# A change to a kernel

A Trainium2 kernel in raw Bass. Each change is traced through the code before it is run; then its result is given, and at the end why.

## The inputs

From the reference program:

~~~python
D_MODEL = 1024
BATCH = 1
SEQ = 512
DEPTH = 2
N_MIXERS = 2
N_A_LAYERS = (DEPTH + 1) // 2
N_B_LAYERS = DEPTH // 2
D_FF = 2816
CHUNK = 128
A_INNER = D_MODEL
A_GROUPS = 8
A_GROUP_DIM = A_INNER // A_GROUPS
B_HEADS = 16
B_HEAD_DIM = D_MODEL // B_HEADS
Q_BLOCK = 128
RMS_EPS = 1e-6
LN_EPS = 1e-5
kernel_name = "hybrid_gmlp_stickbreak_macaron"
_drawn_inputs = setup_inputs
def setup_inputs(seed: int = 0) -> dict:
    key = jax.random.key(seed)
    ks = jax.random.split(key, 16)
    f32 = jnp.float32
    def dense(k, shape, fan_in):
        return jax.random.normal(k, shape, f32) * (fan_in ** -0.5)
    x = jax.random.normal(ks[0], (BATCH, SEQ, D_MODEL), f32)
    norm_pre = 1.0 + 0.05 * jax.random.normal(ks[1], (DEPTH, 3, D_MODEL), f32)
    norm_post = 1.0 + 0.05 * jax.random.normal(ks[2], (DEPTH, 3, D_MODEL), f32)
    ffn_w_gate = dense(ks[3], (DEPTH, 2, D_MODEL, D_FF), D_MODEL)
    ffn_w_up = dense(ks[4], (DEPTH, 2, D_MODEL, D_FF), D_MODEL)
    ffn_w_down = dense(ks[5], (DEPTH, 2, D_FF, D_MODEL), D_FF)
    a_w_in = dense(ks[6], (N_A_LAYERS, D_MODEL, 2 * A_INNER), D_MODEL)
    a_ln_g = 1.0 + 0.05 * jax.random.normal(ks[7], (N_A_LAYERS, A_INNER), f32)
    a_w_s = dense(ks[8], (N_A_LAYERS, A_GROUPS, CHUNK, CHUNK), CHUNK)
    a_b_s = 1.0 + 0.1 * jax.random.normal(ks[9], (N_A_LAYERS, A_GROUPS, CHUNK), f32)
    a_w_out = dense(ks[10], (N_A_LAYERS, A_INNER, D_MODEL), A_INNER)
    b_w_qkv = dense(ks[11], (N_B_LAYERS, D_MODEL, 3 * D_MODEL), D_MODEL)
    b_w_o = dense(ks[12], (N_B_LAYERS, D_MODEL, D_MODEL), D_MODEL)
    return {"x": x, "norm_pre": norm_pre, "norm_post": norm_post,
            "ffn_w_gate": ffn_w_gate, "ffn_w_up": ffn_w_up, "ffn_w_down": ffn_w_down,
            "a_w_in": a_w_in, "a_ln_g": a_ln_g, "a_w_s": a_w_s, "a_b_s": a_b_s,
            "a_w_out": a_w_out, "b_w_qkv": b_w_qkv, "b_w_o": b_w_o}
def setup_inputs(seed=0):
    import zlib
    import numpy as np
    out = dict(_drawn_inputs(seed))
    spreads = {}
    factors = {}
    for name, (base, spread) in spreads.items():
        noise = np.random.default_rng([zlib.crc32(name.encode()), seed]).standard_normal(out[name].shape)
        drawn = base * np.exp(spread * noise) if base else spread * noise
        out[name] = __import__('jax').numpy.asarray(drawn.astype(out[name].dtype))
    for name, factor in factors.items():
        out[name] = (out[name] * factor).astype(out[name].dtype)
    return out
~~~

## The kernel

This version passes the check below. Parts that the changes do not touch are left out, as marked.

~~~python
from contextlib import ExitStack
import concourse.bass as bass
from concourse import mybir
from concourse.alu_op_type import AluOpType as ALU
ACT = mybir.ActivationFunctionType
F32 = mybir.dt.float32
F32R = mybir.dt.float32r
BF16 = mybir.dt.bfloat16
P = 128
DM = 1024
KC = DM // P
T = 512
TT = T // P
# ... lines 14 to 17 left out
RMS_EPS = 1e-6
# ... lines 19 to 21 left out
QSCALE = HD ** -0.5
MASKED = -1e30
BQ = [0, 128, 256, 256]
BOFF = [0, 512, 896, 1152]
# ... lines 26 to 28 left out
SUBS = [("ffn", 0, 0), ("gmlp", 0, 0), ("ffn", 0, 1), ("ffn", 1, 0), ("attn", 0, 0), ("ffn", 1, 1)]
# ... lines 30 to 32 left out
NSUB = len(SUBS)
EARLY = 4
LAG = 3
HALF = [slice(0, T // 2), slice(T // 2, T)]
A, B = 0, 1
def build(nc, x, norm_pre, norm_post, w_gate, w_up, w_down, a_w_in, a_ln_g, a_w_s, a_b_s, a_w_out,
          b_w_qkv, b_w_o, out):
    ctx = ExitStack()
    with ctx:
# ... lines 42 to 50 left out
        def sb(name, shape, dt=F32):
            return place(name, shape, dt)[0]
# ... lines 53 to 59 left out
        sqa = sb("sqa", [P, T])
        sqb_at = cursor[0]
        sqb = sb("sqb", [P, T])
        diag = sb("diag", [P, TT, P])
        rbc = sb("rbc", [P, T])
        ident = sb("ident", [P, P])
        ones = sb("ones", [P, P])
        neg_tri = sb("neg_tri", [P, P], F32R)
        neg_ones = sb("neg_ones", [P, P], F32R)
        ident_bf = sb("ident_bf", [P, P], BF16)
# ... lines 70 to 78 stand in the diff
        sq, after_sq = place("sq", [P, KC, T], at=after_m)
        t1, a1 = place("t1", [P, 2, T], at=region)
# ... lines 81 to 98 left out
        o_hi, a1 = place("o_hi", [P, KC, T], F32R, at=a1)
        o_lo, a1 = place("o_lo", [P, KC, T], F32R, at=a1)
# ... lines 101 to 110 left out
        o_tok, _ = place("o_tok", [P, TT, DM], at=after_m)
        assert max(end_ffn, end_attn) <= nc.sbuf_usable_end, (end_ffn, end_attn, nc.sbuf_usable_end)
        psum = ctx.enter_context(nc.psum_tensor("psum", [P, 8 * T], F32))
        bank = [psum[:, i * T:(i + 1) * T] for i in range(8)]
        def sem(name):
            return ctx.enter_context(nc.semaphore(name))
        def halves(name):
            return [sem(name + "_a"), sem(name + "_b")]
# ... lines 119 to 130 left out
        acc_done = halves("acc_done")
        m_evac = halves("m_evac")
        msq_ready = halves("msq_ready")
        msum_ready = halves("msum_ready")
        mtotal_ready = halves("mtotal_ready")
# ... lines 136 to 141 stand in the diff
        xlo_ready = halves("xlo_ready")
        hsq_ready = sem("hsq_ready")
# ... lines 144 to 155 stand in the diff
        hid_hi_ready = sem("hid_hi_ready")
        hid_lo_ready = sem("hid_lo_ready")
# ... lines 158 to 188 left out
        o_ready = sem("o_ready")
# ... lines 190 to 197 stand in the diff
        def gain(pre, s, d):
            _, layer, j = SUBS[s]
            j = {"ffn": 2 * j, "gmlp": 1, "attn": 1}[SUBS[s][0]]
            at = (0 if pre else 6 * KC) + (layer if SUBS[s][0] != "attn" else 1) * 3 * KC + j * KC + d
            return gcol[:, at:at + 1]
        def ffn_index(s):
            return sum(k == "ffn" for k, _, _ in SUBS[:s])
        def wait_out(eng, s, d, half):
# ... lines 206 to 213 left out
                eng.wait_ge(acc_done[A], KC * cut_before + 2 * attn_before + d + 1)
            elif d < KC - 1:
# ... lines 216 to 224 stand in the diff
        def _(sp):
            sp.dma_start(g_rows[0:48, :], norm_pre.rearrange("l j (c p) -> (l j c) p", p=P)).then_inc(g_loaded, 16)
            sp.dma_start(g_rows[48:96, :], norm_post.rearrange("l j (c p) -> (l j c) p", p=P)).then_inc(g_loaded, 16)
            sp.dma_start(g_rows[96:104, :], a_ln_g.rearrange("l (c p) -> (l c) p", p=P)).then_inc(g_loaded, 16)
            def load_x(half):
                for tt in (2 * half, 2 * half + 1):
                    sp.dma_start(x_in[:, tt, :], x[0, tt * P:(tt + 1) * P, :]).then_inc(x_loaded[half], 16)
            load_x(A)
            def load(n, par, src, view):
                if not (isinstance(n, int) and n < 2):
                    sp.wait_ge(lo_ready, n - 1)
                sp.dma_start(view(raw[:, par, :]), src).then_inc(raw_loaded[par], 16)
# ... lines 237 to 242 left out
            for s, (kind, layer, j) in enumerate(SUBS):
# ... lines 244 to 266 left out
                if kind == "gmlp":
# ... lines 268 to 272 left out
                    sp.wait_ge(w_used, n0 + 2)
                    sp.wait_ge(rbc_ready, s + 1)
                    sp.dma_start(ws_raw[:, :, :], a_w_s[0].rearrange("g t s -> t g s")).then_inc(gm_loaded, 16)
# ... lines 276 to 281 left out
                else:
# ... lines 283 to 292 left out
                    with sp.Fori(0, KC // 2) as i:
# ... lines 294 to 296 left out
                with sp.Fori(0, KC // 2) as i:
# ... lines 298 to 305 stand in the diff
        def _(pool):
            pool.memset(ident[:, :], 0.0).then_inc(const_ready, 1)
            pool.memset(ones[:, :], 1.0).then_inc(const_ready, 1)
            pool.memset(eps_col[:, 0:1], RMS_EPS).then_inc(const_ready, 1)
            pool.memset(eps_col[:, 1:2], LN_EPS).then_inc(const_ready, 1)
# ... lines 311 to 320 left out
            def pre_sums(s):
                pool.wait_ge(hsq_ready, 8 * s + 3)
                pool.tensor_tensor(sqa[:, :], m[:, 0, :], m[:, 2, :], ALU.add).then_inc(hsum_even, 1)
                for i, d in enumerate((4, 6)):
                    pool.wait_ge(hsq_ready, 8 * s + d + 1)
                    pool.wait_ge(hsum_even, 3 * s + i + 1)
                    pool.tensor_tensor(sqa[:, :], sqa[:, :], m[:, d, :], ALU.add).then_inc(hsum_even, 1)
            def post(s):
                for half in (A, B):
                    hs = HALF[half]
                    for i, d in enumerate(range(1, 5)):
                        pool.wait_ge(msq_ready[half], 8 * s + d + 1)
                        if d > 1:
                            pool.wait_ge(msum_ready[half], 4 * s + i)
                        pool.tensor_tensor(sqa[:, hs], sqa[:, hs] if d > 1 else sq[:, 0, hs], sq[:, d, hs],
                                           ALU.add).then_inc(msum_ready[half], 1)
                for half in (A, B):
                    hs = HALF[half]
                    for d in range(own_adds(s), KC):
                        pool.wait_ge(applied[half], 8 * s + d + 1)
                        pool.tensor_tensor(h[:, d, hs], h[:, d, hs], m[:, d, hs], ALU.add).then_inc(h_ready[half], 1)
            for s, (kind, _, _) in enumerate(SUBS):
# ... lines 343 to 347 left out
                if kind == "attn":
# ... lines 349 to 354 left out
                    def stage_v(p):
                        pool.tensor_copy(diag[:, :, :], vt[:, :, bass.ds(p * P, P)]).then_inc(vp_copied, 1)
                        pool.wait_ge(vp_copied, p + 1)
                        pool.tensor_tensor(vp_hi[:, :, :], diag[:, :, :],
                                           ones[:, :].rearrange("p (a n) -> p a n", a=1).broadcast_to([P, TT, P]),
                                           ALU.mult).then_inc(vp_ready, 1)
# ... lines 361 to 377 left out
        def _(act):
# ... lines 379 to 381 left out
            def split_unit(pair, par, c):
# ... lines 383 to 385 left out
                act.activation(w_hi[:, 2 * par + c, :], raw[:, c, :], ACT.Copy).then_inc(hi_ready, 1)
            def pre_hi(s, d, half):
                act.wait_ge(h_ready[half], 8 * s + d + 1)
                act.activation(xn_hi[:, d, HALF[half]], h[:, d, HALF[half]], ACT.Copy,
                               scale=gain(True, s, d)).then_inc(xhi_ready[half], 1)
            def pre_squares(s):
                for d in range(KC):
# ... lines 393 to 404 stand in the diff
                    act.wait_ge(m_evac[A], 8 * s + d + 1)
                elif SUBS[s][0] == "attn" and d < KC - 2:
                    act.wait_ge(m_evac[B], d + 1)
                else:
                    src = bank[d][:, HALF[B]]
                act.activation(sq[:, d, HALF[half]], src, ACT.Square).then_inc(msq_ready[half], 1)
            def out_b(s, d):
                wait_out(act, s, d, B)
# ... lines 413 to 425 stand in the diff
                for d in range(KC - 2 if SUBS[s][0] == "attn" else 0, KC):
                    out_square(s, d, A)
            def boundary(s):
                last = s == NSUB
                t = s - 1
                first = KC - 2 if SUBS[t][0] == "attn" else 0
# ... lines 432 to 456 left out
            def start():
# ... lines 458 to 460 left out
                for j in range(KC // 2):
                    act.wait_ge(x_turned[B], j + 1)
                    act.activation(h[:, 2 * j:2 * j + 2, HALF[B]],
                                   bank[XBANK[B][j]][:, :].rearrange("p (c t) -> p c t", c=2),
                                   ACT.Copy).then_inc(h_ready[B], 2)
# ... lines 466 to 473 left out
            for s, (kind, _, _) in enumerate(SUBS):
# ... lines 475 to 480 left out
                if kind == "ffn":
                    q0 = NF * ffn_index(s)
                    def hidden(f, c, pair):
# ... lines 484 to 490 left out
                        act.activation(hid_hi[:, bass.ds(f, 1), :], yf[:, c:c + 1, :], ACT.Copy).then_inc(hid_hi_ready, 1)
# ... lines 492 to 496 left out
                    last = s == NSUB - 1
# ... lines 498 to 501 left out
                        split(b + NF + 10, b % 2)
# ... lines 503 to 509 stand in the diff
                                           accum_out=vst[:, 4 * c + tt:4 * c + tt + 1]).then_inc(v_ready, 1)
# ... lines 511 to 524 left out
                    for tt in range(TT):
                        if tt:
                            act.wait_ge(ln_sq, tt)
                        act.activation(vsq[:, :], v[:, tt, :], ACT.Square, bias=vst[:, 12 + tt:13 + tt],
                                       accum_out=vst[:, 16 + tt:17 + tt]).then_inc(ln_sq, 1)
                    act.wait_ge(ln_sq, TT)
                    act.activation(vst[:, 20:24], vst[:, 16:20], ACT.Sqrt, bias=eps_col[:, 1:2],
                                   scale=1.0 / DM).then_inc(ln_std, 1)
                    act.preload_act_table(ACT.Gelu)
                    act.wait_ge(ws_turned, 1)
                    for q in range(2):
                        act.activation(wsT[:, 4 * q:4 * q + 4, :], bank[4 + q][:, :].rearrange("p (g t) -> p g t", g=4),
                                       ACT.Copy).then_inc(ws_ready, 1)
                    def y_high(g):
                        act.wait_ge(ym_ready, g + 1)
                        act.activation(y_hi[:, g, :], yt[:, g % 2, :], ACT.Copy).then_inc(yhi_ready, 1)
# ... lines 541 to 549 left out
                    split(b + 11, (b + 11) % 2)
                    split(b + 12, b % 2)
# ... lines 552 to 558 stand in the diff
                    def qk_high(p, par, c):
                        act.wait_ge(qy_ready, 2 * p + c + 1)
                        act.activation(qk_hi[:, par, c, :], qy[:, c, :], ACT.Copy,
                                       scale=QSCALE if c == 0 else 1.0).then_inc(qk_hi_ready, 1)
                    def keep_exp(n, e):
# ... lines 564 to 569 left out
                        act.activation(e_t[:, e, :], e_t[:, e, :], ACT.Exp, scale=-1.0).then_inc(e_step, 1)
                    def keep_ln(n, e):
                        act.wait_ge(e_step, 4 * n + 3)
                        act.activation(e_t[:, e, :], e_t[:, e, :], ACT.Ln, bias=ones[:, 0:1]).then_inc(e_step, 1)
# ... lines 574 to 577 left out
                    def head_out(n, p, e):
                        act.wait_ge(o_ready, n + 1)
                        rows = slice(HD * e, HD * e + HD)
                        act.activation(o_hi[rows, bass.ds(p, 1), :], bank[6][rows, :].rearrange("p (a n) -> p a n", a=1),
                                       ACT.Copy).then_inc(ohi_ready, 1)
# ... lines 583 to 615 left out
                    def squares(d):
# ... lines 617 to 620 left out
                    squares(1)
                    split(b + 15, (b + 15) % 2)
                    for d in range(2, 5):
                        squares(d)
                    split_unit(b + 16, b % 2, 0)
                    squares(5)
# ... lines 627 to 635 stand in the diff
                dve.wait_ge(hi_ready, 2 * pair + c + 1)
                dve.tensor_tensor(w_lo[:, 2 * par + c, :], raw[:, c, :], w_hi[:, 2 * par + c, :].bitcast(F32),
# ... lines 638 to 641 left out
            def pre_lo(s, d, half):
                hs = HALF[half]
                dve.wait_ge(xhi_ready[half], 8 * s + d + 1)
# ... lines 645 to 650 stand in the diff
                for i, d in enumerate((5, 7)):
                    dve.wait_ge(hsq_ready, 8 * s + d + 1)
                    dve.wait_ge(hsum_odd, 3 * s + i + 1)
# ... lines 654 to 667 stand in the diff
                if SUBS[s][0] == "attn" and d < EARLY:
                    dve.wait_ge(part_ready, EARLY)
                    dve.tensor_tensor(m[:, d, hs], bank[d][:, hs], part[:, d, hs], ALU.add).then_inc(m_evac[half], 1)
                else:
                    dve.tensor_copy(m[:, d, hs], bank[d][:, hs]).then_inc(m_evac[half], 1)
            def post(s):
                for d in range(KC - 2 if SUBS[s][0] == "attn" else 0, KC):
# ... lines 675 to 693 stand in the diff
            def boundary(s):
                last = s == NSUB
                t = s - 1
                def lo(d, half):
                    if not last:
# ... lines 699 to 704 stand in the diff
                        lo(d - LAG, A)
# ... lines 706 to 715 stand in the diff
                        lo(d - LAG, B)
                if last:
# ... lines 718 to 741 left out
            dve.tensor_copy(ident_bf[:, :], ident[:, :]).then_inc(const2_ready, 1)
            dve.wait_ge(gains_turned, 1)
            dve.tensor_copy(gcol[:, 0:NG], bank[3][:, 0:NG]).then_inc(gains_ready, 1)
            for s, (kind, _, _) in enumerate(SUBS):
# ... lines 746 to 751 left out
                dve.wait_ge(rbc_ready, s + 1)
                if kind == "ffn":
                    q0 = NF * ffn_index(s)
                    def hidden(f, c, pair):
                        dve.wait_ge(w_used, 2 * f + (2 * b + 2))
                        dve.tensor_tensor(t1[:, c, :], bank[HB[c]][:, :], rbc[:, :], ALU.mult).then_inc(t1_ready, 1)
# ... lines 758 to 760 left out
                        dve.tensor_tensor(yf[:, c, :], bank[HB[c] + 1][:, :], t1[:, c, :], ALU.mult).then_inc(y_ready, 1)
                        if pair is not None:
                            split_unit(pair, (b + c) % 2, 1)
                        dve.wait_ge(hid_hi_ready, q0 + f + 1)
# ... lines 765 to 771 stand in the diff
                            hidden(2 * i + c, c, 2 * i + (b + c + 2))
                    last = s == NSUB - 1
# ... lines 774 to 778 left out
                if kind == "gmlp":
                    def u_scale(i):
                        pair = b + (0, 3, 6, 7)[i]
                        dve.wait_ge(w_used, 2 * pair + 2)
                        for c in range(2):
                            if i:
                                dve.wait_ge(u_ready, 2 * i + c - 1)
                            dve.tensor_tensor(ut[:, c, :], bank[2 * (i % 2) + c][:, :], rbc[:, :],
                                              ALU.mult).then_inc(ut_ready, 1)
                    def gate_u(g):
                        dve.wait_ge(sp_done, g + 1)
                        dve.wait_ge(gm_loaded, 32)
                        dve.scalar_tensor_tensor(
# ... lines 792 to 795 left out
                            op0=ALU.mult, op1=ALU.add).then_inc(yt_ready, 1)
                        dve.wait_ge(yt_ready, g + 1)
                        dve.wait_ge(u_ready, g + 1)
                        dve.tensor_tensor(yt[:, g % 2, :], yt[:, g % 2, :], u[:, g, :], ALU.mult).then_inc(ym_ready, 1)
# ... lines 800 to 809 left out
                    dve.tensor_tensor(vst[:, 8:12], vst[:, 0:4], vst[:, 4:8], ALU.add).then_inc(ln_step, 1)
                    dve.wait_ge(ln_step, 1)
                    dve.tensor_scalar(vst[:, 12:16], vst[:, 8:12], -1.0 / DM, None, ALU.mult).then_inc(ln_step, 1)
                    split(b + 7, (b + 7) % 2)
                    dve.wait_ge(ln_std, 1)
                    dve.reciprocal(vst[:, 24:28], vst[:, 20:24]).then_inc(ln_step, 1)
                    dve.wait_ge(ln_step, 3)
                    for tt in range(TT):
                        dve.tensor_scalar(v[:, tt, :], v[:, tt, :], vst[:, 12 + tt:13 + tt], vst[:, 24 + tt:25 + tt],
                                          ALU.add, ALU.mult).then_inc(vn_ready, 1)
# ... lines 820 to 830 left out
                if kind == "attn":
# ... lines 832 to 858 left out
                    def head_out(n, p, e):
                        dve.wait_ge(ohi_ready, n + 1)
                        rows = slice(HD * e, HD * e + HD)
                        dve.tensor_tensor(o_lo[rows, bass.ds(p, 1), :], bank[6][rows, :].rearrange("p (a n) -> p a n", a=1),
                                          o_hi[rows, bass.ds(p, 1), :].bitcast(F32), ALU.subtract).then_inc(olo_ready, 1)
# ... lines 864 to 913 left out
                    evac(5)
# ... lines 915 to 923 stand in the diff
                pe.matmul(dst, a_hi, b_hi, start=start, stop=False, skip_group_check=onto)
                pe.matmul(dst, a_hi, b_lo, start=False, stop=False, skip_group_check=onto)
# ... lines 926 to 955 stand in the diff
                for half in (A, B):
                    hs = HALF[half]
                    for k in range(KC):
                        w = slice(k * P, (k + 1) * P)
                        pe.wait_ge(xhi_ready[half], 8 * s + k + 1)
                        for c in range(2):
                            pe.matmul(bank[at + c][:, hs], w_hi[:, 2 * par + c, w], xn_hi[:, k, hs], start=k == 0,
                                      stop=False, skip_group_check=True)
                            pe.matmul(bank[at + c][:, hs], w_lo[:, 2 * par + c, w], xn_hi[:, k, hs], start=False,
                                      stop=False, skip_group_check=True)
                        pe.wait_ge(xlo_ready[half], 8 * s + k + 1)
                        for c in range(2):
                            last = pe.matmul(bank[at + c][:, hs], w_hi[:, 2 * par + c, w], xn_lo[:, k, hs], start=False,
# ... lines 969 to 974 stand in the diff
                for k in range(KC):
                    w = slice(k * P, (k + 1) * P)
                    for c in range(2):
# ... lines 978 to 988 stand in the diff
                pe.wait_ge(lo_ready, 2 * pair + c + 1)
                for kk in range(2):
                    k = 4 * half + 2 * c + kk
                    for tt in range(TT):
                        tk = slice(tt * P, (tt + 1) * P)
                        w = slice(kk * T, (kk + 1) * T)
# ... lines 995 to 1000 left out
            def project_unit(par, c, x_hi, x_lo, start, bank_wait=None):
                for d in range(KC):
                    if bank_wait:
                        bank_wait(d)
                    w = slice(d * P, (d + 1) * P)
# ... lines 1006 to 1018 stand in the diff
                    for d in range(KC):
                        w = slice(d * P, (d + 1) * P)
                        if half == B:
                            pe.wait_ge(m_evac[A], 8 * s + d + 1)
                        last = output_half(bank[d], half, [
# ... lines 1024 to 1026 left out
                            last.then_inc(acc_done[half], 1)
                        else:
# ... lines 1029 to 1042 stand in the diff
            pe.wait_ge(const_ready, 10)
            pe.wait_ge(g_loaded, 48)
            pe.transpose(bank[3][:, 0:NG], g_rows[0:NG, :], ident[0:NG, 0:NG]).then_inc(gains_turned, 1)
            for half in (A, B):
                pe.wait_ge(x_loaded[half], 32)
                for j in range(KC // 2):
# ... lines 1049 to 1052 left out
                    for d in (2 * j, 2 * j + 1):
                        for tt in (2 * half, 2 * half + 1):
                            at = (d % 2) * (T // 2) + (tt % 2) * P
                            last = pe.transpose(bank[XBANK[half][j]][:, at:at + P], x_in[:, tt, d * P:(d + 1) * P],
                                                ident[:, :])
                    last.then_inc(x_turned[half], 1)
            for s, (kind, _, _) in enumerate(SUBS):
                b = BASE[s]
                if kind == "ffn":
                    q0 = NF * ffn_index(s)
# ... lines 1063 to 1069 stand in the diff
                        for c in range(2):
                            pe.wait_ge(y_ready, 2 * i + (q0 + c - 1))
                            columns_pair((b + c) % 2, 2 * i + (b + c), HB[c])
                    def hidden_free(d):
                        if d in HB:
                            pe.wait_ge(y_ready, q0 + NF - 1 + (d == HB[1]))
# ... lines 1076 to 1131 left out
                if kind == "attn":
                    mixer_start(s, b, 3 * TT)
                    def scores(n, e, par):
# ... lines 1135 to 1137 left out
                        for i in range(TT):
# ... lines 1139 to 1141 left out
                            dst = bank[3 * e + at][:, col:col + T - BQ[i]]
# ... lines 1143 to 1150 left out
                    def log_weights(n, e):
                        pe.wait_ge(splo_ready, n + 1)
                        for i in range(TT):
                            at, col = BPOS[i]
                            for c in range(i, TT):
                                dst = bank[3 * e + at][:, col + BQ[c] - BQ[i]:col + T - BQ[i]]
# ... lines 1157 to 1161 left out
                    def weighted(n, p, e):
# ... lines 1163 to 1166 left out
                        for i in range(TT):
                            cols = slice(BOFF[i], BOFF[i] + T - BQ[i])
# ... lines 1169 to 1227 left out
                    for d in range(EARLY, KC - 2):
                        pe.wait_ge(lo_ready, 2 * (b + 12) + d + 1)
# ... lines 1230 to 1235 stand in the diff
                            if half == A:
                                pe.wait_ge(lo_ready, 2 * (b + 12) + d + 1)
                            else:
# ... lines 1239 to 1254 stand in the diff
                last.then_inc(out_turned, 1)
# ... lines 1256 to 1272 left out
~~~

## The check

Each version is built for the chip and then run in the instruction-level simulator with its race detector on. The run must end, and the outputs must be finite and agree with the reference within bounds. A version can fail by a data race, a semaphore race, a deadlock, NaN or inf, wrong values, a read of memory that it has not written, or a refusal by the build. The simulator fills memory that was never written with NaN and refuses most reads of bytes that still belong to an earlier tile.

## Change 1, to the kernel above

~~~diff
--- before.py
+++ after.py
@@ -70,9 +70,12 @@
         mask_bf = sb("mask_bf", [P, 2 * P], BF16)
         NG = 12 * KC + KC
         gcol = sb("gcol", [P, NG])
-        e2 = sb("e2", [P, T])
         std = sb("std", [P, TT])
         rstd = sb("rstd", [P, TT])
+        e2 = sb("e2", [P, TT])
+        m_mean = sb("m_mean", [P, TT])
+        m_root = sb("m_root", [P, TT])
+        m_inv = sb("m_inv", [P, TT])
         eps_col = sb("eps_col", [P, 2])
         region = cursor[0]
         m, after_m = place("m", [P, KC, T], at=region)
@@ -136,6 +139,8 @@
         mmean_ready = halves("mmean_ready")
         mroot_ready = halves("mroot_ready")
         minv_ready = halves("minv_ready")
+        mdiag_ready = halves("mdiag_ready")
+        mbc_ready = halves("mbc_ready")
         applied = halves("applied")
         h_ready = halves("h_ready")
         xhi_ready = halves("xhi_ready")
@@ -144,12 +149,12 @@
         hsum_even = sem("hsum_even")
         hsum_odd = sem("hsum_odd")
         htotal_ready = sem("htotal_ready")
-        hroot_ready = sem("hroot_ready")
+        std_ready = sem("std_ready")
+        rstd_ready = sem("rstd_ready")
+        hdiag_ready = sem("hdiag_ready")
+        hbc_ready = sem("hbc_ready")
         rbc_ready = sem("rbc_ready")
         e2_ready = sem("e2_ready")
-        hcol_ready = sem("hcol_ready")
-        std_ready = sem("std_ready")
-        rstd_ready = sem("rstd_ready")
         t1_ready = sem("t1_ready")
         silu_ready = sem("silu_ready")
         y_ready = sem("y_ready")
@@ -190,8 +195,8 @@
         ohi_ready = sem("ohi_ready")
         olo_ready = sem("olo_ready")
         out_turned = sem("out_turned")
-        out_even = sem("out_even")
-        out_odd = sem("out_odd")
+        out_by_act = sem("out_by_act")
+        out_by_dve = sem("out_by_dve")
         stored = sem("stored")
         def own_adds(s):
             return 2 if s < NSUB - 1 else 4
@@ -216,9 +221,11 @@
                 eng.wait_ge(acc_done[B], (KC - 1) * cut_before + d + 1)
             else:
                 eng.wait_ge(w_used, 2 * BASE[s + 1])
+        COLS = [slice(0, TT // 2), slice(TT // 2, TT)]
+        RBANK = [3, 4]
         XBANK = [(4, 5, 6, 7), (2, 3, 4, 5)]
         HB = [0, 6]
-        TURN = [4, 5, 6, 7, 0, 1, 3, 4]
+        TURN = [5, 6, 7, 0, 1, 2, 3, 4]
         Z0 = [0, 3 * T]
         block = ctx.enter_context(nc.Block())
         @block.sync
@@ -298,8 +305,9 @@
                     for c in range(2):
                         load(n1 + 2 * i + c, c, a_w_out[0, bass.ds((2 * i + c) * P, P), :], flat)
             for tt in range(TT):
-                sp.wait_ge(out_even, tt + 1)
-                sp.wait_ge(out_odd, tt + 1)
+                sp.wait_ge(out_by_act, (2, 4, 5, 6)[tt])
+                if tt >= TT // 2:
+                    sp.wait_ge(out_by_dve, tt - 1)
                 sp.dma_start(out[0, tt * P:(tt + 1) * P, :], o_tok[:, tt, :]).then_inc(stored, 16)
             sp.wait_ge(stored, 16 * TT)
         @block.gpsimd
@@ -393,12 +401,8 @@
                     act.activation(m[:, d, :], h[:, d, :], ACT.Square).then_inc(hsq_ready, 1)
             def pre_root(s):
                 act.wait_ge(htotal_ready, s + 1)
-                act.activation(rbc[:, :], bank[3][:, :], ACT.Sqrt, bias=eps_col[:, 0:1],
-                               scale=1.0 / DM).then_inc(hroot_ready, 1)
-                if SUBS[s][0] != "ffn":
-                    act.wait_ge(hcol_ready, s + 1 - ffn_index(s))
-                    act.activation(std[:, :], bank[2][:, 0:TT], ACT.Sqrt, bias=eps_col[:, 0:1],
-                                   scale=1.0 / DM).then_inc(std_ready, 1)
+                act.activation(std[:, :], bank[2][:, 0:TT], ACT.Sqrt, bias=eps_col[:, 0:1],
+                               scale=1.0 / DM).then_inc(std_ready, 1)
             def out_square(s, d, half):
                 src = m[:, d, HALF[half]]
                 if half == A:
@@ -413,13 +417,13 @@
                 act.activation(m[:, d, HALF[B]], bank[d][:, HALF[B]], ACT.Copy)
                 out_square(s, d, B)
             def out_root(s, half):
-                hs = HALF[half]
+                cols = COLS[half]
                 if SUBS[s][0] == "ffn":
                     act.wait_ge(mmean_ready[half], ffn_index(s) + 1)
-                    act.activation(sqb[:, hs], sqb[:, hs], ACT.Sqrt, scale=4.0).then_inc(mroot_ready[half], 1)
+                    act.activation(m_root[:, cols], m_mean[:, cols], ACT.Sqrt, scale=4.0).then_inc(mroot_ready[half], 1)
                 else:
                     act.wait_ge(mtotal_ready[half], s + 1)
-                    act.activation(sqb[:, hs], bank[2][:, hs], ACT.Sqrt, bias=eps_col[:, 0:1],
+                    act.activation(m_root[:, cols], bank[2][:, cols], ACT.Sqrt, bias=eps_col[:, 0:1],
                                    scale=1.0 / DM).then_inc(mroot_ready[half], 1)
             def post(s):
                 act.preload_act_table(ACT.Sqrt)
@@ -503,7 +507,7 @@
                 if kind == "gmlp":
                     def v_gelu(c):
                         act.wait_ge(w_used, 2 * b + (6 if c == 0 else 12))
-                        act.wait_ge(rstd_ready, s + 1 - ffn_index(s))
+                        act.wait_ge(rstd_ready, s + 1)
                         for tt in range(TT):
                             act.activation(v[:, tt, c * T:(c + 1) * T], bank[4 + tt][:, :], ACT.Gelu,
                                            scale=rstd[:, tt:tt + 1],
@@ -552,7 +556,7 @@
                 if kind == "attn":
                     def v_out(c):
                         act.wait_ge(w_used, 2 * b + (6 if c == 0 else 12))
-                        act.wait_ge(rstd_ready, s + 1 - ffn_index(s))
+                        act.wait_ge(rstd_ready, s + 1)
                         for tt in range(TT):
                             act.activation(vt[:, tt, c * T:(c + 1) * T], bank[4 + tt][:, :], ACT.Copy,
                                            scale=rstd[:, tt:tt + 1]).then_inc(v_ready, 1)
@@ -627,9 +631,10 @@
                     split_unit(b + 16, b % 2, 1)
                 post(s)
             boundary(NSUB)
-            for q in range(1, 2 * TT, 2):
+            for q in (0, 1, 2, 3, 5, 7):
                 act.wait_ge(out_turned, q + 1)
-                act.activation(o_tok[:, q // 2, T:2 * T], bank[TURN[q]][:, :], ACT.Copy).then_inc(out_odd, 1)
+                act.activation(o_tok[:, q // 2, (q % 2) * T:(q % 2 + 1) * T], bank[TURN[q]][:, :],
+                               ACT.Copy).then_inc(out_by_act, 1)
         @block.vector
         def _(dve):
             def split_unit(pair, par, c):
@@ -645,6 +650,10 @@
                 dve.scalar_tensor_tensor(out=xn_lo[:, d, hs], in0=h[:, d, hs], scalar=gain(True, s, d),
                                          in1=xn_hi[:, d, hs].bitcast(F32), op0=ALU.mult,
                                          op1=ALU.subtract).then_inc(xlo_ready[half], 1)
+            def diagonals(inv, tiles):
+                for tt in tiles:
+                    last = dve.tensor_scalar(diag[:, tt, :], ident[:, :], inv[:, tt:tt + 1], None, ALU.mult)
+                return last
             def pre_norm(s):
                 dve.wait_ge(hsq_ready, 8 * s + 4)
                 dve.tensor_tensor(sqb[:, :], m[:, 1, :], m[:, 3, :], ALU.add).then_inc(hsum_odd, 1)
@@ -654,14 +663,15 @@
                     dve.tensor_tensor(sqb[:, :], sqb[:, :], m[:, d, :], ALU.add).then_inc(hsum_odd, 1)
                 b = BASE[s]
                 split(b + 2, b % 2)
-                dve.wait_ge(hroot_ready, s + 1)
-                dve.reciprocal(rbc[:, :], rbc[:, :]).then_inc(rbc_ready, 1)
-                if SUBS[s][0] != "ffn":
-                    dve.wait_ge(std_ready, s + 1 - ffn_index(s))
-                    dve.reciprocal(rstd[:, :], std[:, :]).then_inc(rstd_ready, 1)
-            def post_eps(s):
-                dve.tensor_scalar(e2[:, :], bank[3][:, :], RMS_EPS / DM, RMS_EPS * RMS_EPS, ALU.mult,
-                                  ALU.add).then_inc(e2_ready, 1)
+                dve.wait_ge(std_ready, s + 1)
+                dve.reciprocal(rstd[:, :], std[:, :]).then_inc(rstd_ready, 1)
+                dve.wait_ge(rstd_ready, s + 1)
+                diagonals(rstd, range(TT)).then_inc(hdiag_ready, 1)
+                if SUBS[s][0] == "ffn":
+                    dve.scalar_tensor_tensor(out=e2[:, :], in0=std[:, :], scalar=RMS_EPS, in1=std[:, :],
+                                             op0=ALU.mult, op1=ALU.mult).then_inc(e2_ready, 1)
+                dve.wait_ge(hbc_ready, s + 1)
+                dve.tensor_copy(rbc[:, :], bank[3][:, :]).then_inc(rbc_ready, 1)
             def out_evac(s, d, half):
                 hs = HALF[half]
                 wait_out(dve, s, d, half)
@@ -675,19 +685,21 @@
                     out_evac(s, d, A)
             def out_mean(s, half):
                 if SUBS[s][0] == "ffn":
-                    hs = HALF[half]
+                    cols = COLS[half]
                     dve.wait_ge(mtotal_ready[half], s + 1)
                     dve.wait_ge(e2_ready, ffn_index(s) + 1)
-                    dve.scalar_tensor_tensor(out=sqb[:, hs], in0=bank[2][:, hs], scalar=1.0 / DM, in1=e2[:, hs],
+                    dve.scalar_tensor_tensor(out=m_mean[:, cols], in0=bank[2][:, cols], scalar=1.0 / DM, in1=e2[:, cols],
                                              op0=ALU.mult, op1=ALU.add).then_inc(mmean_ready[half], 1)
             def out_inverse(s, half):
                 dve.wait_ge(mroot_ready[half], s + 1)
-                dve.reciprocal(sqb[:, HALF[half]], sqb[:, HALF[half]]).then_inc(minv_ready[half], 1)
+                dve.reciprocal(m_inv[:, COLS[half]], m_root[:, COLS[half]]).then_inc(minv_ready[half], 1)
                 dve.wait_ge(minv_ready[half], s + 1)
+                diagonals(m_inv, (2 * half, 2 * half + 1)).then_inc(mdiag_ready[half], 1)
             def step(s, d, half):
                 hs = HALF[half]
                 dve.scalar_tensor_tensor(out=m[:, d, hs], in0=m[:, d, hs], scalar=gain(False, s, d),
-                                         in1=sqb[:, hs], op0=ALU.mult, op1=ALU.mult).then_inc(applied[half], 1)
+                                         in1=bank[RBANK[half]][:, hs], op0=ALU.mult,
+                                         op1=ALU.mult).then_inc(applied[half], 1)
                 if d < own_adds(s):
                     dve.wait_ge(applied[half], 8 * s + d + 1)
                     dve.tensor_tensor(h[:, d, hs], h[:, d, hs], m[:, d, hs], ALU.add).then_inc(h_ready[half], 1)
@@ -699,6 +711,7 @@
                         pre_lo(s, d, half)
                 out_mean(t, A)
                 out_inverse(t, A)
+                dve.wait_ge(mbc_ready[A], t + 1)
                 for d in range(KC):
                     step(t, d, A)
                     if d >= LAG:
@@ -706,10 +719,11 @@
                 out_mean(t, B)
                 lo(5, A)
                 out_inverse(t, B)
+                lo(6, A)
+                dve.wait_ge(mbc_ready[B], t + 1)
                 step(t, 0, B)
-                lo(6, A)
+                lo(7, A)
                 step(t, 1, B)
-                lo(7, A)
                 for d in range(2, KC):
                     step(t, d, B)
                     if d >= LAG:
@@ -765,7 +779,6 @@
                         dve.tensor_tensor(hid_lo[:, bass.ds(f, 1), :], yf[:, c:c + 1, :],
                                           hid_hi[:, bass.ds(f, 1), :].bitcast(F32), ALU.subtract).then_inc(hid_lo_ready, 1)
                     hidden(0, 0, None)
-                    post_eps(s)
                     hidden(1, 1, b + 3)
                     with dve.Fori(1, NF // 2) as i:
                         for c in range(2):
@@ -915,9 +928,9 @@
                     split_unit(b + 16, b % 2, 1)
                 post(s)
             boundary(NSUB)
-            for q in range(0, 2 * TT, 2):
+            for q in (4, 6):
                 dve.wait_ge(out_turned, q + 1)
-                dve.tensor_copy(o_tok[:, q // 2, 0:T], bank[TURN[q]][:, :]).then_inc(out_even, 1)
+                dve.tensor_copy(o_tok[:, q // 2, 0:T], bank[TURN[q]][:, :]).then_inc(out_by_dve, 1)
         @block.tensor
         def _(pe):
             def passes(dst, a_hi, a_lo, b_hi, b_lo, start, stop, onto=False):
@@ -926,30 +939,37 @@
                 return pe.matmul(dst, a_lo, b_hi, start=False, stop=stop, skip_group_check=onto)
             def split_ready(pair):
                 pe.wait_ge(lo_ready, 2 * pair + 2)
+            def totals(dst, squares, tiles, waits=None):
+                for i, x2 in enumerate(squares):
+                    if waits and i:
+                        waits(i)
+                    for tt in tiles:
+                        last = pe.matmul(dst[:, tt:tt + 1], x2[:, tt * P:(tt + 1) * P], ones[:, 0:1],
+                                         start=i == 0 and tt == tiles[0], stop=i == len(squares) - 1,
+                                         skip_group_check=True)
+                return last
             def pre_total(s):
                 pe.wait_ge(hsum_even, 3 * s + 3)
                 pe.wait_ge(hsum_odd, 3 * s + 3)
-                pe.matmul(bank[3][:, :], ones[:, :], sqa[:, :], start=True, stop=False)
-                pe.matmul(bank[3][:, :], ones[:, :], sqb[:, :], start=False, stop=True).then_inc(htotal_ready, 1)
-                if SUBS[s][0] != "ffn":
-                    for i, squares in enumerate((sqa, sqb)):
-                        for tt in range(TT):
-                            last = pe.matmul(bank[2][:, tt:tt + 1], squares[:, tt * P:(tt + 1) * P], ones[:, 0:1],
-                                             start=i == 0 and tt == 0, stop=i == 1, skip_group_check=True)
-                    last.then_inc(hcol_ready, 1)
+                totals(bank[2], [sqa, sqb], range(TT)).then_inc(htotal_ready, 1)
+            def pre_broadcast(s):
+                pe.wait_ge(hdiag_ready, s + 1)
+                pe.matmul(bank[3][:, :], ones[:, :], diag[:, :, :].rearrange("p c t -> p (c t)"), start=True,
+                          stop=True).then_inc(hbc_ready, 1)
             def out_total(s, half):
-                hs = HALF[half]
                 pe.wait_ge(msum_ready[half], 4 * s + 4)
                 if half == A:
                     pe.wait_ge(msq_ready[B], 8 * s + 3)
                 else:
                     pe.wait_ge(mroot_ready[A], s + 1)
-                for i, squares in enumerate((sqa[:, hs], sq[:, 5, hs], sq[:, 6, hs], sq[:, 7, hs])):
-                    if i:
-                        pe.wait_ge(msq_ready[half], 8 * s + 5 + i)
-                    last = pe.matmul(bank[2][:, hs], ones[:, :], squares, start=i == 0, stop=i == 3,
-                                     skip_group_check=True)
-                last.then_inc(mtotal_ready[half], 1)
+                totals(bank[2], [sqa, sq[:, 5, :], sq[:, 6, :], sq[:, 7, :]], (2 * half, 2 * half + 1),
+                       lambda i: pe.wait_ge(msq_ready[half], 8 * s + 5 + i)).then_inc(mtotal_ready[half], 1)
+            def out_broadcast(s, half):
+                pe.wait_ge(mdiag_ready[half], s + 1)
+                pe.wait_ge(msq_ready[B], 8 * s + RBANK[half] + 1)
+                pe.matmul(bank[RBANK[half]][:, HALF[half]], ones[:, :],
+                          diag[:, 2 * half:2 * half + 2, :].rearrange("p c t -> p (c t)"), start=True, stop=True,
+                          skip_group_check=True).then_inc(mbc_ready[half], 1)
             def first_pair(s, pair, at):
                 par = pair % 2
                 split_ready(pair)
@@ -969,6 +989,8 @@
                                              stop=k == KC - 1, skip_group_check=True)
                         if half == A and k == 1 and s:
                             out_total(s - 1, B)
+                        if half == A and k == 4 and s:
+                            out_broadcast(s - 1, B)
                 last.then_inc(w_used, 2)
             def columns_pair(par, pair, at):
                 split_ready(pair)
@@ -978,11 +1000,13 @@
                         last = passes(bank[at + c][:, :], w_hi[:, 2 * par + c, w], w_lo[:, 2 * par + c, w],
                                       xn_hi[:, k, :], xn_lo[:, k, :], k == 0, k == KC - 1)
                 last.then_inc(w_used, 2)
-            def column_unit(par, c, dst):
+            def column_unit(par, c, dst, after=None):
                 for k in range(KC):
                     w = slice(k * P, (k + 1) * P)
                     last = passes(dst[:, :], w_hi[:, 2 * par + c, w], w_lo[:, 2 * par + c, w],
                                   xn_hi[:, k, :], xn_lo[:, k, :], k == 0, k == KC - 1)
+                    if after and k < KC - 1:
+                        after(k)
                 last.then_inc(w_used, 1)
             def tokens_unit(pair, half, c):
                 par = pair % 2
@@ -1006,13 +1030,15 @@
                     last = passes(bank[d][:, :], w_hi[:, 2 * par + c, w], w_lo[:, 2 * par + c, w], x_hi, x_lo,
                                   start, True, onto=not start)
                 last.then_inc(w_used, 1)
-            def output_half(dst, half, units):
+            def output_half(dst, half, units, after=None):
                 hs = HALF[half]
                 for i, (a_hi, a_lo, x_hi, x_lo, start) in enumerate(units):
                     stop = i == len(units) - 1
                     pe.matmul(dst[:, hs], a_hi, x_hi[:, hs], start=start, stop=False, skip_group_check=True)
                     pe.matmul(dst[:, hs], a_hi, x_lo[:, hs], start=False, stop=False, skip_group_check=True)
                     last = pe.matmul(dst[:, hs], a_lo, x_hi[:, hs], start=False, stop=stop, skip_group_check=True)
+                    if after and not stop:
+                        after(i)
                 return last
             def project_last(s, par, x_hi, x_lo):
                 for half in (A, B):
@@ -1029,14 +1055,16 @@
                             last.then_inc(w_used, 2)
                         if half == B and d == 3:
                             out_total(s, A)
+                        if half == B and d == 5:
+                            out_broadcast(s, A)
             def mixer_start(s, b, v_count):
                 first_pair(s, b, 0)
                 tokens_unit(b + 1, 0, 0)
                 pre_total(s)
                 tokens_unit(b + 1, 0, 1)
+                pre_broadcast(s)
                 tokens_pair(b + 2, 1)
                 pe.wait_ge(rbc_ready, s + 1)
-                pe.wait_ge(rstd_ready, s + 1 - ffn_index(s))
                 columns_pair((b + 3) % 2, b + 3, 2)
                 pe.wait_ge(v_ready, v_count)
                 tokens_pair(b + 4, 0)
@@ -1063,7 +1091,8 @@
                     first_pair(s, b, HB[0])
                     for c in range(2):
                         pe.wait_ge(lo_ready, 2 * (b + 1) + c + 1)
-                        column_unit((b + 1) % 2, c, bank[HB[1] + c])
+                        column_unit((b + 1) % 2, c, bank[HB[1] + c],
+                                    lambda k: pre_broadcast(s) if c == 1 and k == 2 else None)
                         if c == 0:
                             pre_total(s)
                     with pe.Fori(1, NF // 2) as i:
@@ -1230,6 +1259,11 @@
                         for k in range(KC):
                             last = from_heads((b + d // 2) % 2, d % 2, bank[d], k, k == 0, k == KC - 1)
                         last.then_inc(w_used, 1)
+                    def norm_a(s, d, i):
+                        if (d, i) == (KC - 2, 4):
+                            out_total(s, A)
+                        if (d, i) == (KC - 1, 2):
+                            out_broadcast(s, A)
                     for half in (A, B):
                         for d in (KC - 2, KC - 1):
                             slot = 2 * ((b + d // 2) % 2) + d % 2
@@ -1239,16 +1273,14 @@
                                 pe.wait_ge(m_evac[A], 8 * s + d + 1)
                             last = output_half(bank[d], half, [
                                 (w_hi[:, slot, k * P:(k + 1) * P], w_lo[:, slot, k * P:(k + 1) * P],
-                                 o_hi[:, k, :], o_lo[:, k, :], k == 0) for k in range(KC)])
+                                 o_hi[:, k, :], o_lo[:, k, :], k == 0) for k in range(KC)],
+                                lambda i: norm_a(s, d, i) if half == B else None)
                             last.then_inc(acc_done[A] if half == A else w_used, 1)
-                            if half == B and d == KC - 2:
-                                out_total(s, A)
             out_total(NSUB - 1, B)
+            out_broadcast(NSUB - 1, B)
             for q in range(2 * TT):
                 if q % TT == 0:
                     pe.wait_ge(h_ready[q // TT], 8 * NSUB + 8)
-                if q == 2 * TT - 1:
-                    pe.wait_ge(out_even, 1)
                 for c in range(4):
                     last = pe.transpose(bank[TURN[q]][:, c * P:(c + 1) * P],
                                         h[:, 4 * (q % 2) + c, (q // 2) * P:(q // 2 + 1) * P], ident[:, :])
~~~

### Trace

1. Hunks in order.
 - Buffers: `e2` shrinks from [P,T] to [P,TT]; `m_mean`, `m_root`, `m_inv` [P,TT] are new.
 - Semaphores: `mdiag_ready`, `mbc_ready` (halves), `hdiag_ready`, `hbc_ready` added; `hroot_ready`, `hcol_ready` removed; `out_even/odd` become `out_by_act/dve`.
 - Constants: `COLS`, `RBANK=[3,4]`, a new `TURN`.
 - SP: store waits.
 - ACT: `pre_root` and `out_root` work on [P,TT] columns; `rstd_ready` waits become `s+1`; final copies of q 0,1,2,3,5,7.
 - DVE: `diagonals`, `pre_norm`, `out_mean`, `out_inverse`; `step` reads `bank[RBANK[half]]`; `boundary` reordered; `post_eps` removed; q 4,6.
 - PE: `totals`, `pre_broadcast`, `out_broadcast` and their call sites; the `out_even` wait removed.

2. Arithmetic. `totals` multiplies a 128-token slice of squares as stationary by `ones[:, 0:1]`, so `bank[2][t, tt]` is the sum of squares of token tt*128+t. `diagonals` gives `diag[k,tt,t]=inv[k,tt]` when k=t. `ones` transposed times that yields inv[t,tt] on every partition at column tt*128+t, the layout of `rbc`. Old e2 was eps*sum/DM + eps², or eps*(mean+eps); new e2 is `std*RMS_EPS*std`, the same. The FFN root keeps `scale=4.0`, and the mixers keep `eps_col` and `1/DM`. Values agree.

3. Accumulation bits in bank 2. Does `start=i == 0 and tt == tiles[0]` lose a column? The first matmul clears the bank's written bits, as the Trainium skill's PSUM page states; the second column then overwrites and later squares add. For half B, tiles (2,3), the clear touches only the bits of columns 0 and 1, whose data was consumed: PE waits `mroot_ready[A]`, which follows `mmean_ready[A]` in an FFN and the direct ACT read otherwise. Closed.

4. Bank 2 and the squares. `out_total(s,A)` waits `msq_ready[B] >= 8s+3`, so d=2 half B has been squared and copied out. The waits callback at i=1 is `8s+6`, matching `sq[:,5,:]`; i=3 gives 8s+8. These line up.

5. Bank 3 for half A. `out_broadcast(s,A)` comes after d=5, half B. It waits `msq_ready[B] >= 8s+4`, meaning d=3 half B has left bank 3, and `m_evac[A]` was already awaited past d=3. PE then writes banks 6 and 7 while DVE `step` reads bank 3. The next writer of bank 3 is `pre_broadcast(s+1)`, behind `first_pair`, whose xlo waits follow every step. No collision.

6. Bank 4 for half B. Between sub-layers, the write is in `first_pair` at half A, k=4, after `msq_ready[B] >= 8(s-1)+5`. `first_pair` uses banks 0 and 1. The mixers' `tokens_unit` writes banks 4..7; could it hit a DVE read of bank 4? `first_pair` half B waits `xlo_ready[B] >= 8s+8`, and DVE issues `lo(7,B)` after `step(7,B)`; VectorE is strict FIFO. Closed by that wait.

7. Deadlock at half B. PE reaches k=4 after `xlo_ready[A] >= 8s+5`, so lo(4,A) is done. DVE's A loop runs lo(0)..lo(4) with steps 3..7, then `out_mean(t,B)`, which needs PE's k=1 total: only lo(0), lo(1). Then lo(5), `out_inverse` (incrementing `mdiag_ready[B]`), lo(6), and only then the `mbc_ready[B]` wait. PE at k=4 needs nothing beyond lo(4) and mdiag. The moved lo(7,A) needs `pre_hi` of 7; its input `h_ready[A]` comes from half A. ACT's order there is in omitted lines.

8. Deadlock at half A. PE stops after d=5 of half B for `mdiag_ready[A]`, needing ACT's `out_root(A)`. `acc_done[B]` was raised for d=0..5 already, so the `acc_done[B]` waits of ACT's `out_b` up to 5 are met. A cycle would form if `out_root(A)` sat behind out_b(6). For attention the stop is at (7,2), after out_b(6)'s `w_used`. ACT's boundary body is left out and unchanged; nothing printed shows such a placement. DVE needs no later PE work: `post` evacuates only half A.

9. Deadlock at the pre-norm. FFN: total after column unit c=0; broadcast in c=1 after k=2. The lambda sees the current c. DVE does `split(b+2)`, whose slot was freed by `first_pair`, then waits std, whose input is `htotal_ready`. PE can continue three k steps and wait `hdiag_ready`. In the mixer the broadcast follows `tokens_unit(b+1,0,1)`. Both are satisfiable from printed waits; ACT's call order is omitted.

10. Reuse of `diag`. DVE's pre-norm write follows its own waits on `mbc_ready[A]` and `[B]`; the post write follows `hbc_ready`. Pool's `stage_v` overwrites diag in attention: it consumes `vt`, made by `v_out` behind `w_used >= 2b+6`, after `tokens_pair(b+2,1)`, which PE issues after the broadcast; matmuls complete in program order. Pool's exact v wait is omitted. The later DVE write is downstream of attention's values. Closed on the printed chain.

11. Same-engine hazards. `rstd` is read behind `rstd_ready`, `m_inv` behind `minv_ready`. Only the last diagonal increments, but VectorE is a strict FIFO and PE's wait follows that last one. `e2` is awaited through `e2_ready >= ffn_index+1`; DVE increments it once per FFN. `rstd_ready` is now once per sub-layer, matching `s+1`. The removed PE wait on rstd is covered by `rbc_ready`, a later increment on DVE.

12. Operands. `step` has one PSUM input and SBUF output. The diag rhs is [P,512] or [P,256] fp32, within one bank. The ACT root reads `bank[2][:, cols]` with matching [P,2] output. `e2` frees more space than the new columns take.

13. Ending. `TURN` now has eight distinct banks, so the removed `out_even` wait guards nothing. q 0..2 use banks 5..7, emptied since `out_total(5,B)` waited for `msq_ready[B]` 8s+8. q=7 uses bank 4 after `h_ready[B]`, so all steps are over. ACT counts: tile 0 needs 2, tile 1 needs 4, q5 makes 5, q7 makes 6; DVE 1 and 2 for tiles 2 and 3. `o_tok` overlies `sq`, whose last PE reads precede `out_turned`, and Pool's reads precede `msum_ready`. Good.

14. Forecast. The riskiest access is DVE's read of bank 4 in `step(·,B)` against mixer tokens, closed by `pe.wait_ge(xlo_ready[half], 8 * s + k + 1)`. The remaining exposure is a cycle through ACT's omitted boundary order around `out_broadcast(s, A)`. On printed lines the version is expected to pass.

Verdict before the run: it passes the check (chance of passing: 80 in 100).

### Result

The version passed the check.

## Why change 1 passed

A near version failed with a data race:

~~~text
PsumBankConflict: PSUM bank conflict (core 0): DVE READ(psum) and the earlier PE WRITE(psum) both use PSUM bank 4, partitions 0-31, and nothing orders them: the earlier instruction is PE instruction #9263 and engine DVE is only synchronized with PE instructions through #9259.
Prior Instruction I-9678 :  PE Matmult out=[dt.float32@psum_set+2432:[[4096, 128], [1, 128]]] in=[dt.float32@ident_59_set:[[128, 128], [1, 128]], dt.float32@h_49_set+1536:[[4096, 128], [1, 128]]] start_tensor_calc=True stop_tensor_calc=True is_transpose=True tile_size=(128, 128) tile_position=(0, 0)  update:S[out_turned]++1
[cut]
~~~

From that version to this one (the hunks that bear on the fault; 5 others are left out):

~~~diff
--- before.py
+++ after.py
@@ -226,5 +226,5 @@
         XBANK = [(4, 5, 6, 7), (2, 3, 4, 5)]
         HB = [0, 6]
-        TURN = [4, 5, 6, 7, 0, 1, 3, 4]
+        TURN = [5, 6, 7, 0, 1, 2, 3, 4]
         Z0 = [0, 3 * T]
         block = ctx.enter_context(nc.Block())
~~~

The weakest place is the end of the last sub-layer. `step(5, d, B)` reads bank 4 through `bank[RBANK[half]]`, while PE goes on to the output transposes. For q=0..3 PE waits only for `h_ready[0]` at 8·6+8=56, which is half A. Nothing there orders PE after the half-B steps.

`TURN = [5, 6, 7, 0, 1, 2, 3, 4]` gives those four transposes banks 5, 6, 7 and 0. Bank 4 goes to q=7, behind `h_ready[1]` at 56. That count needs every half-B add, and each add follows its `step`.

The near version had `TURN[0]` = 4. The printed write fits q=0, c=3: output 2432 = 4·512+384, input 1536 = 3·512, so `h[:, 3, 0:128]`. DVE was synchronized only through #9259 and the write is #9263, four PE instructions later. Among the printed DVE reads of bank 4 only a half-B `step` fits: the q=0 copy waits for `out_turned`, so it would already be ordered after that write.

The deciding rule, from the PSUM skill page and the message, is that two engines may not use one bank and quadrant unordered. The five other hunks between the two versions are not shown; no run tests them apart from `TURN`.

On a chip. No chip run of this version is shown, and a pass in the simulator leaves that open.

The trace in hindsight. The forecast was right. Step 13 decided it: "q=7 uses bank 4 after h_ready[B], so all steps are over". Step 14 ranked the mixer tokens' use of bank 4 as riskiest, but the near version broke at the transposes that step 13 covers.

Step 5 is false for the last sub-layer: "The next writer of bank 3 is pre_broadcast(s+1)". For s=5 there is no such call; the next writer is transpose q=6, `TURN[6]` = 3, kept safe by `h_ready[0]` at 56, awaited before q=0, since only half-A steps read bank 3. Step 5 is also false for attention where it says that `out_broadcast(s,A)` "comes after d=5, half B": there `norm_a` calls it at `(KC - 1, 2)`, inside d=7, as step 8 says, and PE then writes only the rest of bank 7.

Step 13 leaves out q=3 in bank 0, which `out_total(NSUB - 1, B)` also frees, through `msq_ready[B]`.

Steps 7, 8, 9 and 10 rested partly on left-out ACT or Pool lines; the pass settles their doubts in the simulator.

To carry over. When a change makes an engine read an operand straight from a PSUM bank for longer, list every later PE writer of that bank, the kernel's closing transposes included, and check that the semaphore gating each one counts past the last such read.
